# A change to a kernel

A Trainium2 kernel in raw Bass. Each change is traced through the code before it is run; then its result is given, and at the end why.

## The inputs

From the reference program:

~~~python
D_MODEL = 1024
BATCH = 1
SEQ = 512
DEPTH = 2
N_MIXERS = 2
N_LAYERS_A = (DEPTH + N_MIXERS - 1) // N_MIXERS
N_LAYERS_B = DEPTH // N_MIXERS
LRU_WIDTH = D_MODEL
LRU_HEADS = 4
LRU_HEAD_DIM = LRU_WIDTH // LRU_HEADS
CONV_WIDTH = 4
LRU_C = 8.0
MIN_RAD = 0.9
MAX_RAD = 0.999
POOL_WINDOWS = (2, 4, 8, 16)
POOL_GROUPS = len(POOL_WINDOWS)
POOL_GROUP_DIM = D_MODEL // POOL_GROUPS
D_FF = 4 * D_MODEL
N_MOD = 6
EPS = 1e-6
GRID_W = 64
HEAD_DIM = 64
NA_HEADS = 6
NA_WIN_H = 8
NA_WIN_W = 16
A_WIDTH = NA_HEADS * HEAD_DIM
MLA_HEADS = 6
MLA_Q_RANK = 256
MLA_KV_RANK = 128
MLA_NOPE = 64
MLA_ROPE = 32
MLA_QK = MLA_NOPE + MLA_ROPE
MLA_V = 64
B_WIDTH = MLA_HEADS * MLA_V
ROPE_THETA = 10000.0
Q_BLOCK = 128
CONV_GROUPS = 4
CONV_CH = CONV_GROUPS * HEAD_DIM
CONV_W = 3
C_WIDTH = CONV_CH
D_MIX = A_WIDTH + B_WIDTH + C_WIDTH
IN_SIZES = (A_WIDTH, A_WIDTH, A_WIDTH, MLA_Q_RANK, MLA_KV_RANK, MLA_ROPE, C_WIDTH, C_WIDTH, C_WIDTH)
IN_COLS = sum(IN_SIZES)
N_EXPERTS = 16
def setup_inputs(seed=0):
    out = dict(first_inputs(seed))
    for name, value in second_inputs(seed + 1).items():
        if name != "x":
            out[name + "_2"] = value
    return out
def setup_inputs(seed=0):
    import zlib
    import numpy as np
    out = dict(_drawn_inputs(seed))
    spreads = {}
    factors = {'lru_b_y': 3.88,
     'lru_b_in': 2.736,
     'lru_conv_b': 2.758,
     'lru_b_a': 8.0,
     'lru_b_x': 8.0,
     'lru_b_out': 3.597,
     'q_norm_a_2': 4.64,
     'k_norm_a_2': 5.401,
     'cq_norm_2': 4.184,
     'q_norm_b_2': 4.882,
     'k_norm_b_2': 4.885,
     'b_router_2': 5.633}
    for name, (base, spread) in spreads.items():
        noise = np.random.default_rng([zlib.crc32(name.encode()), seed]).standard_normal(out[name].shape)
        drawn = base * np.exp(spread * noise) if base else spread * noise
        out[name] = jnp.asarray(drawn.astype(out[name].dtype))
    for name, factor in factors.items():
        out[name] = (out[name] * factor).astype(out[name].dtype)
    return out
~~~

## The kernel

This version passes the check below. Parts that the changes do not touch are left out, as marked.

~~~python
from contextlib import ExitStack
import concourse.bass as bass
from concourse import mybir
F32 = mybir.dt.float32
U32 = mybir.dt.uint32
ACT = mybir.ActivationFunctionType
ALU = mybir.AluOpType
AX = mybir.AxisListType
P = 128
D = 1024
S = 512
KC = D // P
TC = S // P
FF = 4096
FC = FF // P
DEPTH = 2
EPS = 1e-6
WINDOWS = (2, 4, 8, 16)
PAD = 16
# ... lines 20 to 22 left out
RPB_H, RPB_W = 15, 31
B_HEADS, QK, NOPE, ROPE, VD = 6, 96, 64, 32, 64
QR, KVR = 256, 128
CONV = 256
EXPERTS, CAP, EFF = 16, 64, 1024
# ... lines 28 to 33 left out
G_MIX, G_FFN, G_OUT, G_CQ, G_CKV, G_CONV, G_QA, G_KA, G_QB, G_KB = 0, 8, 16, 24, 26, 27, 33, 34, 35, 36
C_ID, C_SEL, C_HM, C_COS, C_SIN, C_INV, C_N = 0, 128, 248, 256, 320, 384, 448
# ... lines 36 to 42 left out
HALF = ((0, 256), (256, 512))
# ... lines 44 to 66 left out
def program(nc, a, out):
    with ExitStack() as ctx:
# ... lines 69 to 73 left out
        def at(lo, n, pat=None, **kw):
            v = arena[:, lo:lo + n]
            return v.rearrange(pat, **kw) if pat else v
        ps = ctx.enter_context(nc.psum_tensor("ps", [P, 8, 512], F32))
        const = sb("const", [P, C_N])
        ident, sel = const[:, C_ID:C_ID + P], const[0:8 * RPB_H, C_SEL:C_SEL + 8 * RPB_H]
# ... lines 80 to 88 left out
        wr = sb("wr", [P, DEPTH, KC, EXPERTS])
        br = sb("br", [P, DEPTH, EXPERTS])
# ... lines 91 to 110 left out
        x_tok = at(24576, 4096, "p (t d) -> p t d", t=TC)
        hnT = at(36896, 4096, "p (k n) -> p k n", k=KC)
        R = 32768
        xn = at(R, 4096, "p (t d) -> p t d", t=TC)
# ... lines 115 to 143 left out
            return at(40992 + 512 * k, 512) if k < 6 else oc[:, k - 6, :]
        def natural(v):
            return v.rearrange("p (r h c) -> p h r c", r=8, c=8)
        def positions(v):
# ... lines 148 to 156 stand in the diff
        aff2 = at(R + 4672, 512)
        top_v = at(R + 5184, 128)
        top_i = at(R + 5312, 64).bitcast(U32)
        idx_f = at(R + 5376, 192)
        gperm = sb("gperm", [P, DEPTH, KC])
        gate_t = at(R + 5568, 16)
        put_i = at(R + 5584, 16).bitcast(U32)
        get_i = at(R + 5600, 16).bitcast(U32)
        get_c = [sb(f"get_c{i}", [CAP, 1], U32) for i in range(2)]
        put_c = [sb(f"put_c{i}", [P, 1], U32) for i in range(2)]
        xg = [at(R + 5632 + 1024 * i, 1024) for i in range(2)]
        xsT = [at(R + 7680 + 512 * i, 512, "p (k n) -> p k n", k=KC) for i in range(2)]
        hid = [at(R + 8704 + 512 * i, 512) for i in range(2)]
        hidt = [at(R + 9728 + 512 * i, 512) for i in range(2)]
        hT2 = [at(R + 10752 + 512 * i, 512, "p (k n) -> p k n", k=4) for i in range(2)]
        ye = [at(R + 11776 + 512 * i, 512) for i in range(2)]
        xn_dram = nc.dram_tensor("xn_rows", (S, D), F32, kind="Internal").ap()
        out_t = out.rearrange("b (t p) d -> p (b t) d", p=P)
        out_rows = out.rearrange("b t (h d) -> (b t h) d", h=2)
        names = """const_in vecB_in vecA_in vec2_in x_in
# ... lines 177 to 183 left out
          n_ss n_inv n_rstd xn_done xt_ps hn_ready gains_in
          proj_ps proj_copied conv_ps conv_copied
            c_normed ct_ps ct_copied p2_ps p2_copied
           st_T    s_ps s_max p_done pt_ps pt_copied o_ps o_done
# ... lines 188 to 194 stand in the diff
        r2_in = [sem(f"ring2_in{s}") for s in range(10)]
        r2_used = [sem(f"ring2_used{s}") for s in range(10)]
        mod_in_s = [sem(f"mod_in{i}") for i in range(3)]
        got = [sem(f"rows_got{i}") for i in range(2)]
        put = [sem(f"rows_put{i}") for i in range(2)]
        PARTS = ((0, 0, 512), (1, 0, 256), (1, 256, 512), (2, 0, 256), (3, 0, 256), (2, 256, 512), (3, 256, 512), (4, 0, 512))
        X_ORDER = ([("x", c) for c in range(KC)] + [("wo", half, c) for half in range(2) for c in range(KC)]
# ... lines 202 to 207 left out
        def sq_tile(q, k):
            u, lo, hi = PARTS[q]
            return hp[:, k, PAD:] if u == 3 else hT[:, k, lo:hi]
        F1_SPLIT, F2_SPLIT = (2, 4), (1, 0)
        F1_BASE, F2_BASE = (0, len(f1_items(F1_SPLIT[0]))), (0, len(f2_items(F2_SPLIT[0])))
        F1_BANKS = (6, 4)
        F2_BANK = ((0, 1, 2, 3, 4, 5, 0, 1, 2, 3, 4, 5), (0, 1, 2, 3, 4, 5, 0, 1))
        POOL_BANK = ((0, 1), (4, 5))
# ... lines 216 to 221 stand in the diff
        T_BANK = (5, 6, 0, 1, 2, 3, 4, 5, 6, 0, 1, 2, 3, 4, 5)
        S_BANK = (0, 1, 6)
        OUT_BANK = (7, 5) + tuple(S_BANK[n % 3] for n in range(22))
        KEYS = ((0, 192), (64, 256), (192, 256), (320, 192))
        KEY_TILES = (((0, 64, 64), (64, 128, 0)), ((0, 128, 0), (128, 128, 0)), ((0, 128, 0), (128, 128, 0)), ((0, 128, 0), (128, 64, 0)))
        V_TILE = ((3, 0), (0, 1), (1, 2), (2, 3))
        LATENT = [(1, 2 * p + hh, 2 * half + t) for p in range(3) for half in range(2) for hh in range(2) for t in range(2)]
# ... lines 229 to 247 left out
        def _(sp):
            sp.dma_start(const[:, :], a["consts"]).then_inc(sm["const_in"], 16)
            sp.dma_start(x_rows, a["x"].rearrange("b (t p) d -> p (b t) d", p=P)).then_inc(sm["x_in"], 16)
# ... lines 251 to 267 left out
            for i, key in enumerate(RING1):
                s, kind = RING1_SLOT[i], key[0]
                before = [RING1[j] for j in range(i) if RING1_SLOT[j] == s]
                if before:
                    name, value = consumed(before[-1])
                    sp.wait_ge(sm[name], value)
                w8 = ring1[s].rearrange("p (k n) -> p k n", k=KC)
                if kind == "mod":
                    sp.dma_start(ring1[s].rearrange("p (k n) -> p k n", k=4),
                                 k_rows(a["w_mod"][0], key[1] * D, (key[1] + 1) * D, 4 * key[2], 4 * key[2] + 4)).then_inc(r1_in[s], 16)
                elif kind in ("in", "y", "out"):
                    w = a["lru_w_" + kind][0]
                    sp.dma_start(w8, k_rows(w, 512 * key[1], 512 * key[1] + 512)).then_inc(r1_in[s], 16)
# ... lines 281 to 285 left out
                elif kind == "f1":
                    sp.dma_start(w8, k_rows(a["ffn_w1"][key[1]], 512 * key[2], 512 * key[2] + 512)).then_inc(r1_in[s], 16)
# ... lines 288 to 290 left out
                if key == ("f2", 0, 7):
                    sp.wait_ge(sm["mod_ps"], 12)
                    for g in range(4):
                        sp.dma_start(pool_w[:, g, :, :], a["pool_w"][0, g].rearrange("(i p) n -> p i n", p=P)).then_inc(sm["x_in"], 16)
            sp.wait_ge(sm["f2_ps"], F2_BASE[1] + 8)
            sp.wait_ge(sm["x_done"], len(X_ORDER))
            for l in range(DEPTH):
# ... lines 298 to 300 left out
                for s, c0, n in ((0, 1152, 416), (4, 1568, 384), (5, 1952, 384), (2, 384, 384), (1, 0, 384), (3, 768, 384)):
                    if l:
                        sp.wait_ge(r2_used[s], loads_before(s, LOADS))
                    sp.dma_start(ring2[s][:, 0:KC * n].rearrange("p (k n) -> p k n", k=KC), w_in[:, :, c0:c0 + n]).then_inc(r2_in[s], 16)
                    if s == 0:
                        sp.dma_start(ring2[0][:, 3328:4096], a["w_ukv_2"][l]).then_inc(r2_in[0], 16)
                        if l:
                            sp.wait_ge(sm["x_ready"], X_READY[l])
                    elif s in (1, 2):
                        sp.dma_start(ring2[s][:, 3072:3648], uq[:, s - 1, :]).then_inc(r2_in[s], 16)
                def load(n):
                    e, part = divmod(n, 6)
                    s, free, _, _ = expert_load(l, n)
                    if n >= 10:
                        sp.wait_ge(r2_used[s], free)
                    else:
# ... lines 317 to 325 stand in the diff
                    sp.dma_start(ring2[s], half.rearrange("(p k) n -> p (k n)", k=4)).then_inc(r2_in[s], 16)
                sp.wait_ge(sm["conv_ps"], 6 * l + 6)
                for i, k in enumerate((6, 0)):
                    sp.dma_start(ring2[5].rearrange("p (k n) -> p k n", k=4)[:, 2 * i:2 * i + 2], w_out[:, k:k + 2, :]).then_inc(r2_in[5], 16)
                sp.wait_ge(sm["p2_ps"], 16 * l + 16)
                sp.dma_start(ring2[0].rearrange("p (k n) -> p k n", k=4), w_out[:, 2:6, :]).then_inc(r2_in[0], 16)
# ... lines 332 to 334 left out
        def _(act):
# ... lines 336 to 340 left out
            A(small[:, 0, :], vB[:, B_C:B_C + 8], ACT.Tanh, scale=0.5).then_inc(sm["cond_t"], 1)
            def squares(q, ks=range(KC)):
                u, lo, hi = PARTS[q]
                for k in ks:
                    act.wait_ge(sm["x_done"], x_value(q, k))
                    A(sq_tile(q, k), xT[:, k, lo:hi], ACT.Square).then_inc(sm["sq_done"], 1)
            def root(q):
                u, lo, hi = PARTS[q]
                act.wait_ge(sm["inv_done"], q + 1)
                A(tmp[1][:, lo:hi], tmp[0][:, lo:hi], ACT.Sqrt).then_inc(sm["rstd_done"], 1)
            def scaled(q):
                u, lo, hi = PARTS[q]
                l, g, sh = u // 2, 5 + u, (0, 3)[u % 2]
                act.wait_ge(sm["gain_done"], u + 1)
                if u == 2:
                    act.wait_ge(sm["mod_cols"], 12)
                for k in range(KC):
                    act.wait_ge(sm["hn_part"], 8 * q + k + 1)
                    dst = hp[:, k, PAD:] if u == 2 else hT[:, k, lo:hi]
# ... lines 360 to 365 left out
            A(small[:, 2, :], small[:, 1, :], ACT.Exp, scale=-1.0).then_inc(sm["cond_t"], 1)
            A(small[:, 3, :], vA[:, 88:96], ACT.Copy, scale=0.5).then_inc(sm["lru_const"], 1)
            A(small[:, 4, :], vA[:, 96:104], ACT.Copy, scale=0.5).then_inc(sm["lru_const"], 1)
            root(0)
            for n in range(2):
                act.wait_ge(sm["mrow_ps"], 2 * n + 2)
                A(mrow[0], ps[:, 2 + 2 * n, :], ACT.Copy).then_inc(sm["mrow_sb"], 1)
# ... lines 373 to 416 left out
            for c in range(KC):
                act.wait_ge(sm["lru_T"], c + 1)
                A(xr[:, c, 0:512], xr[:, c, 0:512], ACT.Sqrt, bias=tiny[:, 0:1]).then_inc(sm["sqrt_done"], 1)
# ... lines 420 to 423 left out
            def ffn(l):
                for i, (c, lo, hi) in enumerate(f1_items(F1_SPLIT[l])):
# ... lines 426 to 429 left out
                    A(tmp[2 + i % 2][:, lo:hi], ps[:, i % F1_BANKS[l], lo:hi], ACT.Relu).then_inc(sm["relu_done"], 1)
# ... lines 431 to 452 left out
            ffn(1)
            squares(7)
            root(7)
# ... lines 456 to 474 stand in the diff
                def conv_in(c):
# ... lines 476 to 482 stand in the diff
                root(0, st[:, 24:32], st[:, 16:24])
                for c in range(4):
                    conv_in(c)
                for i in range(3):
                    act.wait_ge(sm["ct_ps"], 3 * l + i + 1)
                    A(cT[:, i, :], ps[:, i, :], ACT.Copy, scale=gain[:, G_CQ + i:G_CQ + i + 1]).then_inc(sm["ct_copied"], 1)
                for c in range(4, 6):
                    conv_in(c)
                for j in range(2):
                    act.wait_ge(sm["conv_sq"], 2 * l + j + 1)
                    A(cv[:, j, :], cv[:, 2 + j, :], ACT.Square)
                    A(oc[:, j, :], cv[:, 2 + j, :], ACT.Copy, scale=gain[:, G_OUT + 6 + j:G_OUT + 7 + j]).then_inc(sm["conv_out"], 1)
                for t in range(TC):
                    act.wait_ge(sm["proj_ps"], 12 * l + 4 + t + 1)
                    A(ktok[:, t, :], ps[:, K_BANK[t], 0:384], ACT.Copy).then_inc(sm["proj_copied"], 1)
                for t in range(TC):
                    if t == 2:
                        root(1, kr_, kinv)
                    for i in range(4):
                        g = 4 * t + i
                        act.wait_ge(sm["p2_ps"], 16 * l + g + 1)
                        src = ps[:, UP_BANK[g % 7], 0:288 if i < 2 else 384].rearrange("p (h d) -> p h d", h=3)
                        if i < 2:
                            A(qb[:, t, 3 * i:3 * i + 3, :], src, ACT.Copy).then_inc(sm["p2_copied"], 1)
# ... lines 507 to 510 left out
                for q in range(4):
                    act.wait_ge(sm["bias_ps"], 6 * l + q + 1)
                    A(bias_i.rearrange("p x (r c) -> p r x c", c=8)[:, 2 * q:2 * q + 2],
                      ps[:, BIAS_BANK[q], 0:384].rearrange("p (r x c) -> p r x c", r=2, c=8), ACT.Copy).then_inc(sm["bias_copied"], 1)
                for q in range(2):
                    act.wait_ge(sm["bias_ps"], 6 * l + 4 + q + 1)
# ... lines 517 to 519 left out
                    ins.then_inc(sm["bias_copied"], 1)
                for p in range(3):
                    act.wait_ge(sm["q_ps"], 3 * l + p + 1)
                    A(qT[:, p, :], ps[:, Q_BANK[p], :], ACT.Copy)
                    A(sqq[:, p, :], ps[:, Q_BANK[p], :], ACT.Square).then_inc(sm["q_copied"], 1)
                root(2, br_, binv)
                act.wait_ge(sm["cs_ps"], 2 * l + 2)
                for m in range(4):
                    act.wait_ge(sm["proj_ps"], 12 * l + 8 + m + 1)
                    A(va[:, m, :], ps[:, V_BANK[m], 0:384], ACT.Copy).then_inc(sm["proj_copied"], 1)
                root(3, qr_, qinv)
                for g in range(15):
                    if g < 3:
                        act.wait_ge(sm["st_T"], 15 * l + g + 1)
                        A(kT[:, g, :], ps[:, T_BANK[g], :], ACT.Copy, scale=gprod[:, 0:1]).then_inc(sm["tk_copied"], 1)
                    elif g % 2 == 0:
                        act.wait_ge(sm["st_T"], 15 * l + g + 1)
                        A(kTb[0:QK, g // 2 - 2, :], ps[0:QK, T_BANK[g], :], ACT.Copy, scale=gprod[0:QK, 1:2]).then_inc(sm["tk_copied"], 1)
                def out_pair(n):
# ... lines 539 to 543 left out
                    if n >= 2:
                        act.wait_ge(sm["t_ps"], 6 * l + n - 1)
                    A(natural(sqm[kind]), heads, ACT.Square).then_inc(sm["o_done"], 1)
                for i in range(NU + 5):
                    if i - 5 in U_LAST:
                        out_pair(U_LAST.index(i - 5))
                    if i < NU:
# ... lines 551 to 553 left out
                        if kind == 0:
                            n = KEYS[t][1]
                            for hh in range(2):
                                x = prob[i % 4][:, 256 * hh:256 * hh + n]
                                ins = A(x, x, ACT.Exp, bias=st[:, 32 + 2 * c + hh:33 + 2 * c + hh],
                                        accum_out=st[:, 40 + 2 * c + hh:41 + 2 * c + hh])
                        else:
                            ins = A(prob[i % 4], ps[:, S_BANK[i % 3], :], ACT.Exp, bias=st[:, 33 + 2 * c:34 + 2 * c],
                                    scale=br_[:, 6 * t + h:6 * t + h + 1], accum_out=st[:, 40 + 2 * c:41 + 2 * c])
                        ins.then_inc(sm["p_exp"], 1)
                    if 2 <= i < NU + 2:
# ... lines 565 to 567 left out
                        if kind == 0:
                            if j >= 6:
                                act.wait_ge(sm["o_ps"], 18 * l + O_VALUE[j - 6])
                            dst, src = probT[j // 3 % 2], ps[:, 2 + j % 2, :]
                        else:
                            g = j // 6
                            if g >= 2:
                                act.wait_ge(sm["o_ps"], 18 * l + O_VALUE[6 * g - 7])
                            dst = ptb[g % 2][:, h % 2, :, P * (t % 2):P * (t % 2) + P]
# ... lines 577 to 583 stand in the diff
                act.wait_ge(sm["lg_max"], l + 1)
                A(lg.rearrange("p t e -> p (t e)"), lg.rearrange("p t e -> p (t e)"), ACT.Exp).then_inc(sm["lg_exp"], 1)
                for e in range(EXPERTS):
                    b, n = e % 2, l * 16 + e
                    s, _, done, _ = expert_load(l, 6 * e + 1)
                    act.wait_ge(r2_used[s], done)
                    A(hidt[b], ps[:, 2 * b, :], ACT.Tanh, scale=0.5).then_inc(sm["g_tanh"], 1)
                    act.wait_ge(sm["ht_ps"], n + 1)
                    A(hT2[b].rearrange("p k n -> p (k n)"), ps[:, 4, :], ACT.Copy).then_inc(sm["ht_copied"], 1)
                for i in range(2):
                    act.wait_ge(put[i], 16 * (l + 1) * 8)
                if l == 0:
                    act.dma_start(x_tok, out_t).then_inc(sm["x_ready"], 16)
        @block.vector
        def _(dve):
# ... lines 599 to 610 left out
            V.tensor_scalar(cond_z[:, :, 0:1], small[:, 14, :].unsqueeze(2), 0.5, None, mul).then_inc(sm["cond"], 1)
# ... lines 612 to 617 left out
            def mod_columns(n):
# ... lines 619 to 622 left out
                if j in (1, 4):
# ... lines 624 to 626 left out
                    V.scalar_tensor_tensor(small[:, 5 + u, :], modc[:, 8 * n:8 * n + 8], 1.0, vA[:, g:g + 8], add, mul) \
                        .then_inc(sm["gain_done"], 1)
# ... lines 629 to 647 left out
            def mean_square(q):
                u, lo, hi = PARTS[q]
# ... lines 650 to 652 left out
            def normed(q):
                u, lo, hi = PARTS[q]
# ... lines 655 to 745 left out
            def wo(q, c):
                u, lo, hi = PARTS[q]
# ... lines 748 to 767 left out
            def ffn_out(l, i):
                c, lo, hi = f2_items(F2_SPLIT[l])[i]
# ... lines 770 to 772 left out
            def pool(half, g):
                q, win = (3, 5)[half], WINDOWS[g]
                lo, hi = HALF[half]
# ... lines 776 to 778 left out
                src = x0 = hp[:, 2 * g:2 * g + 2, :]
                w, n = 1, 0
                while w < win:
                    dst = pw[n % 2]
                    chain(V.tensor_tensor(dst[:, :, 2 * w - 1:], src[:, :, 2 * w - 1:], src[:, :, w - 1:PAD + 256 - w], add))
                    src, w, n = dst, 2 * w, n + 1
# ... lines 785 to 792 left out
            def pool_out(half, c):
                lo, hi = HALF[half]
# ... lines 795 to 873 left out
            for t in range(TC):
                for half in range(2):
                    n = 2 * t + half
                    dve.wait_ge(sm["fin_T"], n + 1)
                    ins = V.tensor_copy(x_tok[:, t, 512 * half:512 * half + 512], ps[:, n % 4, :])
                    ins.then_inc(sm["fin_copied"], 1)
            dve.wait_ge(sm["fin_copied"], 8)
            dve.wait_ge(sm["vec_T"], 3)
            V.tensor_copy(v2[:, :], ps[:, 7, 128:128 + DEPTH * VROWS]).then_inc(sm["vec_cols"], 1)
            dve.wait_ge(sm["vec_cols"], 3)
            chain(V.memset(st[:, 156:157], 0.0))
            V.tensor_copy(st[:, 157:158], st[:, 156:157]).then_inc(sm["x_ready"], 16)
# ... lines 886 to 899 stand in the diff
                V.tensor_tensor(gprod[0:HD, 1:2], gain[0:HD, G_QB:G_QB + 1], gain[0:HD, G_KB:G_KB + 1], mul)
                cos = const[:, C_COS:C_COS + 64].rearrange("p (t n) -> p t n", t=TC)
                sin = const[:, C_SIN:C_SIN + 64].rearrange("p (t n) -> p t n", t=TC)
                for i, tab in enumerate((rope_q, rope_k)):
                    g1, g2 = (qkg[:, i, l:l + 1, NOPE + 16 * n:NOPE + 16 * n + 16].to_broadcast([P, TC, 16]) for n in range(2))
# ... lines 905 to 911 left out
                V.tensor_reduce(st[:, 16:20], p3sq[:, :, 0:QR], AX.X, add)
                chain(V.tensor_reduce(st[:, 20:24], p3sq[:, :, QR:], AX.X, add))
                V.tensor_scalar(st[:, 16:20], st[:, 16:20], 1.0 / QR, EPS, mul, add)
                chain(V.tensor_scalar(st[:, 20:24], st[:, 20:24], 1.0 / KVR, EPS, mul, add))
                V.reciprocal(st[:, 16:24], st[:, 16:24]).then_inc(sm["st_inv"], 1)
# ... lines 917 to 923 left out
                dve.wait_ge(sm["st_rt"], 5 * l + 1)
                for t in range(TC):
                    V.tensor_scalar(p3[:, t, 0:QR], p3[:, t, 0:QR], st[:, 24 + t:25 + t], None, mul)
                    V.tensor_scalar(p3[:, t, QR:384], p3[:, t, QR:384], st[:, 28 + t:29 + t], None, mul).then_inc(sm["c_normed"], 1)
# ... lines 928 to 930 left out
                for j in range(2):
# ... lines 932 to 938 left out
                    V.tensor_tensor(cv[:, 2 + j, :], o, cv[:, 2 + j, :], mul).then_inc(sm["conv_sq"], 1)
                dve.wait_ge(sm["conv_sq"], 2 * l + 2)
# ... lines 941 to 946 left out
                V.reciprocal(kinv, kinv).then_inc(sm["st_inv"], 1)
                dve.wait_ge(sm["st_rt"], 5 * l + 2)
                k24 = ktok.rearrange("p t (h d) -> p (t h) d", d=HD)
                V.tensor_tensor(k24, k24, kr_.unsqueeze(2).to_broadcast([P, 24, HD]), mul).then_inc(sm["k_normed"], 1)
# ... lines 951 to 970 left out
                V.tensor_tensor(x2, ropet[2], ropet[3], add).then_inc(sm["q_normed"], 1)
# ... lines 972 to 984 left out
                V.tensor_copy(bias_3[0:HD], bias_i[0:HD, 0:18]).then_inc(sm["bias_done"], 1)
# ... lines 986 to 990 left out
                dve.wait_ge(sm["st_rt"], 5 * l + 4)
                def added(n):
                    grp, t, half = n // 8, n % 8 // 2, n % 2
                    if n == 7:
                        dve.wait_ge(sm["t_ps"], 6 * l + 6)
                        chain(V.tensor_reduce(ainv, ps[:, 7, 28:52].rearrange("p (t o) -> p t o", o=3), AX.X, add))
                        chain(V.tensor_scalar(ainv, ainv, 1.0 / A_W, EPS, mul, add))
                        V.reciprocal(ainv, ainv).then_inc(sm["st_inv"], 1)
                    if n == 8:
                        dve.wait_ge(sm["st_rt"], 5 * l + 5)
# ... lines 1001 to 1003 left out
                    if n >= 8:
                        dve.wait_ge(sm["x_added"], 24 * l + n - 7)
                    V.scalar_tensor_tensor(x, ps[:, OUT_BANK[n], :], r, x, mul, add).then_inc(sm["x_added"], 1)
                for i in range(NU + 1):
# ... lines 1008 to 1029 left out
                    if i >= 1:
# ... lines 1031 to 1035 left out
                        chain(V.reciprocal(st[:, 48 + 2 * c:48 + 2 * c + m], st[:, 40 + 2 * c:40 + 2 * c + m]))
                        for hh in range(m):
                            x = prob[j % 4] if kind else prob[j % 4][:, 256 * hh:256 * hh + KEYS[t][1]]
                            ins = V.tensor_scalar(x, x, st[:, 48 + 2 * c + hh:49 + 2 * c + hh], None, mul)
                        ins.then_inc(sm["p_done"], 1)
# ... lines 1041 to 1056 stand in the diff
                chain(V.tensor_reduce(st[:, 12:16], lg, AX.X, add))
                chain(V.reciprocal(st[:, 12:16], st[:, 12:16]))
                V.tensor_tensor(lg, lg, st[:, 12:16].unsqueeze(2).to_broadcast([P, TC, EXPERTS]), mul).then_inc(sm["aff_done"], 1)
                dve.wait_ge(sm["aff_ps"], l + 1)
                chain(V.tensor_copy(aff[0:EXPERTS], ps[0:EXPERTS, 7, :]))
                for r in range(CAP // 8):
                    src, dst = (aff, aff2) if r % 2 == 0 else (aff2, aff)
                    v8 = top_v[0:EXPERTS, 8 * r:8 * r + 8]
                    chain(V.max(v8, src[0:EXPERTS]))
                    ins = V.max_index(top_i[0:EXPERTS, 8 * r:8 * r + 8], v8, src[0:EXPERTS])
                    if r < CAP // 8 - 1:
                        ins = V.match_replace(dst[0:EXPERTS], v8, src[0:EXPERTS], -1.0)
                    chain(ins)
                V.tensor_copy(top_v[0:EXPERTS, CAP:], top_v[0:EXPERTS, 0:CAP])
                chain(V.tensor_copy(idx_f[0:EXPERTS, 128:192], top_i[0:EXPERTS]))
                row = idx_f[0:EXPERTS, 128:192]
                V.tensor_scalar(idx_f[0:EXPERTS, 0:64], row, 2.0, None, mul)
                V.tensor_scalar(idx_f[0:EXPERTS, 64:128], row, 2.0, 1.0, mul, add).then_inc(sm["idx_done"], 1)
# ... lines 1075 to 1097 left out
        def _(pe):
            mm, tr = nc.tensor.matmul, nc.tensor.transpose
            pe.wait_ge(sm["const_in"], 16)
            pe.wait_ge(sm["vecB_in"], 48)
            tr(ps[:, 5, 0:B_ROWS], vrow[0:B_ROWS, 1, :], ident[0:B_ROWS, 0:B_ROWS]).then_inc(sm["vec_T"], 1)
# ... lines 1103 to 1123 left out
            def mod_sum(n):
# ... lines 1125 to 1130 left out
                for k in range(KC):
                    src = mrow[k // 4][:, P * (k % 4):P * (k % 4) + P] if n < 2 else mod_acc[n % 2][:, P * k:P * k + P]
                    ins = mm(ps[:, 7, 8 * n + k:8 * n + k + 1], src, ones[:, 0:1], start=True, stop=True)
                ins.then_inc(sm["mod_ps"], 1)
            def norm(q):
                u, lo, hi = PARTS[q]
                pe.wait_ge(sm["sq_sum"], q)
                mm(ps[:, 6, lo:hi], ones[:, :], sq_tile(q, 0), start=True, stop=True).then_inc(sm["ss_done"], 1)
# ... lines 1139 to 1198 left out
            def wo(n, ks):
                q, c = divmod(n, KC)
                _, lo, hi = PARTS[q + 1]
# ... lines 1202 to 1222 left out
            def wp(half, g):
                lo, hi = HALF[half]
# ... lines 1225 to 1262 left out
            def ffn_out(l, i):
                c, lo, hi = f2_items(F2_SPLIT[l])[i]
# ... lines 1265 to 1288 left out
            norm(7)
# ... lines 1290 to 1292 left out
            tr(ps[:, 7, 128:128 + n], vrow[0:n, 2, :], ident[0:n, 0:n]).then_inc(sm["vec_T"], 1)
            for t in range(TC):
                for half in range(2):
                    n = 2 * t + half
                    if n >= 4:
                        pe.wait_ge(sm["fin_copied"], n - 3)
                    for k in range(4):
                        pe.wait_ge(sm["fin_done"], 4 * half + k + 1)
                        ins = tr(ps[:, n % 4, P * k:P * k + P], hT[:, 4 * half + k, P * t:P * t + P], ident)
# ... lines 1302 to 1321 stand in the diff
                def weights(s, n):
                    return landed(s, IN_LANDS[s])[:, 0:KC * n].rearrange("p (k n) -> p k n", k=KC)
                def token_rows(out_ps, cols, w):
                    for k in range(KC):
                        ins = mm(out_ps, hnT[:, k, cols:cols + out_ps.shape[0]], w[:, k, :], start=(k == 0), stop=(k == KC - 1))
                    return ins
                def features(bank, w, c0):
# ... lines 1329 to 1336 stand in the diff
                def conv_in(c):
                    s, j = divmod(CONV_I[c], 3)
                    if c >= 4:
                        pe.wait_ge(sm["conv_copied"], 6 * l + c - 3)
# ... lines 1341 to 1344 left out
                for i in range(3):
                    for t in range(TC):
                        ins = tr(ps[:, i, P * t:P * t + P], p3[:, t, P * i:P * i + P], ident)
# ... lines 1348 to 1355 left out
                pe.wait_ge(sm["conv_out"], 2 * l + 2)
# ... lines 1357 to 1359 left out
                ins.then_inc(sm["cs_ps"], 1)
# ... lines 1361 to 1378 left out
                pe.wait_ge(sm["tbl_in"], 256 * (l + 1))
# ... lines 1380 to 1473 left out
                def turned(i):
# ... lines 1475 to 1481 left out
                    if kind == 0:
                        for hh in range(2):
                            for kt, (lo, n, row) in enumerate(KEY_TILES[t]):
                                dst, src = ps[row:row + n, bank, 256 * hh + P * kt:256 * hh + P * kt + P], prob[i % 4][:, 256 * hh + lo:256 * hh + lo + n]
# ... lines 1486 to 1490 left out
                def values(i):
# ... lines 1492 to 1509 left out
                    else:
                        g, half = i // 6, t // 2
# ... lines 1512 to 1516 left out
                def pair_sums(n):
# ... lines 1518 to 1522 left out
                    ins.then_inc(sm["t_ps"], 1)
                def wout(n):
                    grp, t, half = n // 8, n % 8 // 2, n % 2
                    if n == 0:
                        pe.wait_ge(sm["st_inv"], 5 * l + 4)
# ... lines 1528 to 1531 left out
                    else:
                        pe.wait_ge(sm["x_added"], 24 * l + n - 2)
# ... lines 1534 to 1553 left out
                    if i >= NU:
                        wout(i - NU + 2)
                pair_sums(4)
                wout(6)
# ... lines 1558 to 1569 stand in the diff
                ins.then_inc(sm["aff_ps"], 1)
                pe.wait_ge(sm["idx_done"], l + 1)
                tr(ps[:, 6, 64:80], top_v[0:EXPERTS, :], ident[0:EXPERTS, 0:EXPERTS])
                tr(ps[:, 6, 80:96], idx_f[0:EXPERTS, 0:128], ident[0:EXPERTS, 0:EXPERTS])
                tr(ps[0:CAP, 6, 96:112], idx_f[0:EXPERTS, 128:192], ident[0:EXPERTS, 0:EXPERTS]).then_inc(sm["idx_ps"], 1)
                pe.wait_ge(sm["idx_cols"], l + 1)
                for e in range(EXPERTS):
# ... lines 1577 to 1580 left out
                    for k in range(KC):
                        q, kk = divmod(k, 4)
                        src = xg[b][0:CAP, 512 * q:512 * q + 512].rearrange("c (p k) -> c k p", k=4)[:, kk, :]
                        ins = tr(ps[:, 5, CAP * k:CAP * k + CAP], src, ident[0:CAP, 0:CAP])
# ... lines 1585 to 1671 left out
                    G.tensor_copy(get_c[b][:, :], get_i[0:CAP, e:e + 1]).then_inc(sm["col_set"], 1)
# ... lines 1673 to 1677 left out
                    G.tensor_copy(put_c[b][:, :], put_i[:, e:e + 1]).then_inc(sm["col_set"], 1)
# ... lines 1679 to 1693 left out
def constants():
# ... lines 1695 to 1702 left out
    half = ROPE // 2
# ... lines 1704 to 1734 left out
~~~

## The check

Each version is built for the chip and then run in the instruction-level simulator with its race detector on. The run must end, and the outputs must be finite and agree with the reference within bounds. A version can fail by a data race, a semaphore race, a deadlock, NaN or inf, wrong values, a read of memory that it has not written, or a refusal by the build. The simulator fills memory that was never written with NaN and refuses most reads of bytes that still belong to an earlier tile. The race detector takes semaphore waits and drains, with what follows from them, as order. Queue order serves between TensorE's matmuls and transposes, except in the row-tile case below; on another engine it does not order a compute instruction's write after an earlier compute instruction's read, whatever the distance. It also counts as data races, when nothing orders them, two engines on one PSUM bank and 32-partition quadrant, reads included; two matmuls from different row tiles of one tiling mode into one bank and quadrant; and two Pool instructions in which different Q7 cores both read or both write the same 16 partitions, the cores being counted from each operand's start partition. A wait on an engine's compute instruction covers its earlier compute instructions. Most reads of SBUF or PSUM bytes last written under another tensor's name are refused, padding included.

## Change 1, to the kernel above

~~~diff
--- before.py
+++ after.py
@@ -148,9 +148,9 @@
             return v.rearrange("p (h r c) -> p r h c", r=8, c=8)
         def grid(v):
             return v.rearrange("p (r h c) -> p r h c", r=8, c=8)
-        W = R + 11776
+        W = 44576
         wr_l = at(W, KC * EXPERTS, "p (k e) -> p k e", k=KC)
-        lg_T = at(W + 128, 512)
+        xT_r = [at(38912 + 1024 * i, 1024) for i in range(2)]
         lg = at(R + 4096, 64, "p (t e) -> p t e", t=TC)
         st = sb("st", [P, 160])
         aff = at(R + 4160, 512)
@@ -188,7 +188,7 @@
                wout_ps x_added acc_saved xn_saved
           lg_ps lg_max lg_exp aff_done aff_ps idx_done idx_ps idx_cols
           xst_ps xs_ready  g_tanh  hid_done ht_ps ht_copied  ye_done
-          dve_step  gain_done  col_set fin_copied     lt_sb tbl_in conv_sq conv_out cs_ps st_inv st_rt k_normed q_normed q_ps q_copied bias_ps bias_copied bias_done
+          dve_step  gain_done  col_set fin_copied      tbl_in conv_sq conv_out cs_ps st_inv st_rt k_normed q_normed q_ps q_copied bias_ps bias_copied bias_done wr_set xl_ready
           tk_copied tq_copied s_half sc_done p_exp t_ps pool_step""".split()
         sm = {n: sem(n) for n in names}
         r1_in = [sem(f"ring1_in{s}") for s in range(4)]
@@ -216,6 +216,7 @@
         WO_BANK = (2, 3, 4, 5, 0, 1)
         MOD_AT = {(0, 19): 5, (0, 26): 6, (0, 34): 7, (0, 100): 8, (0, 102): 9, (0, 103): 10, (0, 105): 11}
         X_READY = (16, 32)
+        X_BANK = (2, 4)
         CONV_I = (0, 4, 2, 1, 5, 3)
         K_BANK, UP_BANK, BIAS_BANK = (3, 0, 1, 2), (4, 5, 6, 0, 1, 2, 3), (6, 0, 1, 2, 3, 4)
         Q_BANK, V_BANK = (5, 6, 0), (1, 2, 3, 4)
@@ -317,9 +318,10 @@
                         name, value = {0: ("wout_ps", 24 * l + 24), 1: ("q_ps", 3 * l + 3), 2: ("p2_ps", 16 * l + 16),
                                        3: ("o_ps", 18 * l + 18), 4: ("sc_done", 12 * l + 12), 5: ("wout_ps", 24 * l + 16),
                                        6: ("acc_saved", 16 * l + 16), 7: ("wout_ps", 24 * l + 8),
-                                       8: ("t_ps", 6 * l + 6), 9: ("xt_ps", 16 * l + 16)}[s]
+                                       8: ("t_ps", 6 * l + 6), 9: ("xn_saved", 16 * l + 16)}[s]
                         sp.wait_ge(sm[name], value)
-                        if s == 9:
+                        if s == 6:
+                            sp.wait_ge(sm["xt_ps"], 16 * l + 16)
                             sp.wait_ge(sm["xn_saved"], 16 * l + 16)
                     w = a[("w_gate_2", "w_up_2", "w_down_2")[part // 2]][l, e]
                     half = w[512 * (part % 2):512 * (part % 2) + 512, :]
@@ -456,19 +458,33 @@
             for l in range(DEPTH):
                 act.wait_ge(sm["x_ready"], X_READY[l])
                 gain = v2[:, l * VROWS:l * VROWS + VROWS]
-                def norm2(w):
+                def norm():
                     for t in range(TC):
-                        if w == 1:
-                            act.wait_ge(sm["x_added"], 24 * l + 18 + 2 * t)
                         A(xn[:, t, :], x_tok[:, t, :], ACT.Square, accum_out=st[:, t:t + 1]).then_inc(sm["n_ss"], 1)
-                    act.wait_ge(sm["n_inv"], l * 2 + (w + 1))
+                    act.wait_ge(sm["n_inv"], 4 * l + 1)
                     A(st[:, 8:12], st[:, 4:8], ACT.Sqrt).then_inc(sm["n_rstd"], 1)
                     for k in range(KC):
-                        act.wait_ge(sm["xt_ps"], l * 16 + (8 * w + k + 1))
-                        dst, src = hnT[:, k, :], ps[:, 4 + k % 2, :]
-                        if w == 0:
-                            dst, src = positions(dst), grid(src)
-                        A(dst, src, ACT.Copy, scale=gain[:, (G_MIX, G_FFN)[w] + k:(G_MIX, G_FFN)[w] + k + 1]).then_inc(sm["hn_ready"], 1)
+                        act.wait_ge(sm["xt_ps"], 16 * l + k + 1)
+                        A(positions(hnT[:, k, :]), grid(ps[:, 4 + k % 2, :]), ACT.Copy, scale=gain[:, G_MIX + k:G_MIX + k + 1]) \
+                            .then_inc(sm["hn_ready"], 1)
+                def router_square(t):
+                    if t < 3:
+                        act.wait_ge(sm["x_added"], 24 * l + 18 + 2 * t)
+                        A(xn[:, t, :], x_tok[:, t, :], ACT.Square, accum_out=st[:, t:t + 1]).then_inc(sm["n_ss"], 1)
+                        return
+                    for half, c in ((0, 3), (1, 15)):
+                        act.wait_ge(sm["x_added"], 24 * l + 23 + half)
+                        A(xn[:, t, 512 * half:512 * half + 512], x_tok[:, t, 512 * half:512 * half + 512], ACT.Square,
+                          accum_out=st[:, c:c + 1]).then_inc(sm["n_ss"], 1)
+                def router_root(i, lo, hi):
+                    act.wait_ge(sm["n_inv"], 4 * l + 2 + i)
+                    A(st[:, 8 + lo:8 + hi], st[:, 4 + lo:4 + hi], ACT.Sqrt).then_inc(sm["n_rstd"], 1)
+                def router_turned(t):
+                    for half in range(2):
+                        act.wait_ge(sm["xt_ps"], 16 * l + 9 + 2 * t + half)
+                        if t == 2:
+                            act.wait_ge(sm["lg_ps"], 4 * l + 1)
+                        A(xT_r[t % 2][:, 512 * half:512 * half + 512], ps[:, X_BANK[t % 2] + half, :], ACT.Copy).then_inc(sm["hn_ready"], 1)
                 def root(i, out_r, inv):
                     act.wait_ge(sm["st_inv"], 5 * l + i + 1)
                     A(out_r, inv, ACT.Sqrt).then_inc(sm["st_rt"], 1)
@@ -476,7 +492,7 @@
                     act.wait_ge(sm["conv_ps"], 6 * l + c + 1)
                     A(natural(cv[:, CONV_I[c], :]), ps[:, 4 + c % 4, :].rearrange("p (h r c) -> p h r c", r=8, c=8), ACT.Copy) \
                         .then_inc(sm["conv_copied"], 1)
-                norm2(0)
+                norm()
                 for t in range(TC):
                     act.wait_ge(sm["proj_ps"], 12 * l + t + 1)
                     A(p3[:, t, :], ps[:, t, 0:416], ACT.Copy).then_inc(sm["proj_copied"], 1)
@@ -577,7 +593,16 @@
                             src = ps[:, 2 + j % 2, :].rearrange("p (k n) -> p k n", k=TC)
                         A(dst, src, ACT.Copy).then_inc(sm["pt_copied"], 1)
                 root(4, ar_, ainv)
-                norm2(1)
+                router_square(0)
+                router_turned(0)
+                router_root(0, 0, 1)
+                router_square(1)
+                router_turned(1)
+                router_root(1, 1, 2)
+                router_square(2)
+                router_turned(2)
+                router_square(3)
+                router_root(2, 2, 4)
                 act.dma_start(out_t, x_tok).then_inc(sm["acc_saved"], 16)
                 act.wait_ge(sm["xn_done"], l * 8 + 8)
                 act.dma_start(xn_dram.rearrange("(t p) d -> p t d", p=P), xn).then_inc(sm["xn_saved"], 16)
@@ -886,14 +911,12 @@
             for l in range(DEPTH):
                 dve.wait_ge(sm["x_ready"], X_READY[l])
                 gain = v2[:, l * VROWS:l * VROWS + VROWS]
-                def norm2(w):
-                    dve.wait_ge(sm["n_ss"], l * 8 + (4 * w + 4))
-                    chain(V.tensor_scalar(st[:, 4:8], st[:, 0:4], 1.0 / D, EPS, mul, add))
-                    V.reciprocal(st[:, 4:8], st[:, 4:8]).then_inc(sm["n_inv"], 1)
-                    dve.wait_ge(sm["n_rstd"], l * 2 + (w + 1))
-                    for t in range(TC):
-                        V.tensor_scalar(xn[:, t, :], x_tok[:, t, :], st[:, 8 + t:9 + t], None, mul).then_inc(sm["xn_done"], 1)
-                norm2(0)
+                dve.wait_ge(sm["n_ss"], 9 * l + 4)
+                chain(V.tensor_scalar(st[:, 4:8], st[:, 0:4], 1.0 / D, EPS, mul, add))
+                V.reciprocal(st[:, 4:8], st[:, 4:8]).then_inc(sm["n_inv"], 1)
+                dve.wait_ge(sm["n_rstd"], 4 * l + 1)
+                for t in range(TC):
+                    V.tensor_scalar(xn[:, t, :], x_tok[:, t, :], st[:, 8 + t:9 + t], None, mul).then_inc(sm["xn_done"], 1)
                 dve.wait_ge(sm["gains_in"], 16 * 10)
                 V.memset(gprod[HD:P, 1:2], 1.0)
                 V.tensor_tensor(gprod[:, 0:1], gain[:, G_QA:G_QA + 1], gain[:, G_KA:G_KA + 1], mul)
@@ -1041,16 +1064,39 @@
                     if i == 3:
                         added(0)
                         added(1)
+                def router_inverse(i, lo, hi):
+                    dve.wait_ge(sm["n_ss"], 9 * l + 5 + i + (hi - lo) // 2 * 2)
+                    if hi == TC:
+                        chain(V.tensor_tensor(st[:, 3:4], st[:, 3:4], st[:, 15:16], add))
+                    chain(V.tensor_scalar(st[:, 4 + lo:4 + hi], st[:, lo:hi], 1.0 / D, EPS, mul, add))
+                    V.reciprocal(st[:, 4 + lo:4 + hi], st[:, 4 + lo:4 + hi]).then_inc(sm["n_inv"], 1)
+                def router_rows(t):
+                    dve.wait_ge(sm["n_rstd"], 4 * l + 2 + min(t, 2))
+                    V.tensor_scalar(xn[:, t, :], x_tok[:, t, :], st[:, 8 + t:9 + t], None, mul).then_inc(sm["xn_done"], 1)
+                def router_logits(t):
+                    dve.wait_ge(sm["lg_ps"], 4 * l + t + 1)
+                    src = ps[:, 1, 0:16] if t == 3 else ps[:, 7, 64 + 16 * t:80 + 16 * t]
+                    return V.scalar_tensor_tensor(lg[:, t, :], src, st[:, 8 + t:9 + t], br[:, l, :], mul, add)
                 for n in range(2, 24):
                     added(n)
-                chain(V.tensor_copy(wr_l.rearrange("p k e -> p (k e)"),
-                                    wr[:, l, :, :].rearrange("p k e -> p (k e)")))
-                norm2(1)
-                dve.wait_ge(sm["lg_ps"], l * 2 + 1)
-                V.tensor_copy(lg_T[0:EXPERTS], ps[0:EXPERTS, 6, :]).then_inc(sm["lt_sb"], 1)
-                dve.wait_ge(sm["lg_ps"], l * 2 + 2)
-                b = br[:, l:l + 1, :].to_broadcast([P, TC, EXPERTS])
-                chain(V.tensor_tensor(lg, ps[:, 7, 0:64].rearrange("p (t e) -> p t e", t=TC), b, add))
+                    if n == 8:
+                        V.tensor_tensor(wr_l, wr[:, l, :, :], gain[:, G_FFN:G_FFN + KC].unsqueeze(2).to_broadcast([P, KC, EXPERTS]), mul) \
+                            .then_inc(sm["wr_set"], 1)
+                    if n in (19, 21):
+                        router_inverse((n - 19) // 2, (n - 19) // 2, (n - 17) // 2)
+                    elif n in (20, 22):
+                        router_rows((n - 20) // 2)
+                for half in range(2):
+                    dve.wait_ge(sm["xt_ps"], 16 * l + 15 + half)
+                    if half == 0:
+                        dve.wait_ge(sm["lg_ps"], 4 * l + 2)
+                    V.tensor_copy(xT_r[1][:, 512 * half:512 * half + 512], ps[:, X_BANK[1] + half, :]).then_inc(sm["xl_ready"], 1)
+                router_inverse(2, 2, 4)
+                router_rows(2)
+                router_rows(3)
+                for t in range(TC):
+                    ins = router_logits(t)
+                chain(ins)
                 chain(V.tensor_reduce(st[:, 12:16], lg, AX.X, ALU.max))
                 V.tensor_tensor(lg, lg, st[:, 12:16].unsqueeze(2).to_broadcast([P, TC, EXPERTS]), sub).then_inc(sm["lg_max"], 1)
                 dve.wait_ge(sm["lg_exp"], l + 1)
@@ -1302,20 +1348,32 @@
                     ins.then_inc(sm["fin_T"], 1)
             pe.wait_ge(sm["gains_in"], 16 * 10)
             for l in range(DEPTH):
-                def norm2(w):
-                    pe.wait_ge(sm["xn_done"], l * 8 + (4 * w + 4))
-                    for k in range(KC + w):
+                def norm():
+                    pe.wait_ge(sm["xn_done"], 8 * l + 4)
+                    for k in range(KC):
                         if k >= 2:
-                            pe.wait_ge(sm["hn_ready"], l * 16 + (8 * w + k - 1))
-                        if k < KC:
-                            for t in range(TC):
-                                ins = tr(ps[:, 4 + k % 2, P * t:P * t + P], xn[:, t, P * k:P * k + P], ident)
-                            ins.then_inc(sm["xt_ps"], 1)
-                        if w == 1 and k >= 1:
-                            pe.wait_ge(sm["hn_ready"], l * 16 + (8 + k))
-                            ins = mm(ps[0:EXPERTS, 6, :], wr_l[:, k - 1, :], hnT[:, k - 1, :], start=(k == 1), stop=(k == KC))
-                    if w == 1:
-                        ins.then_inc(sm["lg_ps"], 1)
+                            pe.wait_ge(sm["hn_ready"], 14 * l + k - 1)
+                        for t in range(TC):
+                            ins = tr(ps[:, 4 + k % 2, P * t:P * t + P], xn[:, t, P * k:P * k + P], ident)
+                        ins.then_inc(sm["xt_ps"], 1)
+                def router_turned(t):
+                    for half in range(2):
+                        pe.wait_ge(sm["x_added"], 24 * l + 17 + 2 * t + half)
+                        if t >= 2:
+                            pe.wait_ge(sm["hn_ready"], 14 * l + 9 + 2 * (t - 2) + half)
+                        for k in range(4):
+                            ins = tr(ps[:, X_BANK[t % 2] + half, P * k:P * k + P], x_tok[:, t, 512 * half + P * k:512 * half + P * k + P], ident)
+                        ins.then_inc(sm["xt_ps"], 1)
+                def router_logits(t):
+                    dst = ps[:, 1, 0:16] if t == 3 else ps[:, 7, 64 + 16 * t:80 + 16 * t]
+                    for k in range(KC):
+                        if k % 4 == 0:
+                            if t < 3:
+                                pe.wait_ge(sm["hn_ready"], 14 * l + 9 + 2 * t + k // 4)
+                            else:
+                                pe.wait_ge(sm["xl_ready"], 2 * l + 1 + k // 4)
+                        ins = mm(dst, xT_r[t % 2][:, P * k:P * k + P], wr_l[:, k, :], start=(k == 0), stop=(k == KC - 1))
+                    ins.then_inc(sm["lg_ps"], 1)
                 def landed(s, n):
                     pe.wait_ge(r2_in[s], 16 * (l * (R2_LANDS[s] + loads_before(s, LOADS)) + n))
                     return ring2[s]
@@ -1329,8 +1387,8 @@
                     for k in range(KC):
                         ins = mm(ps[:, bank, :], w[:, k, c0:c0 + P], hnT[:, k, :], start=(k == 0), stop=(k == KC - 1))
                     return ins
-                norm2(0)
-                pe.wait_ge(sm["hn_ready"], l * 16 + 8)
+                norm()
+                pe.wait_ge(sm["hn_ready"], 14 * l + 8)
                 w = weights(0, 416)
                 for t in range(TC):
                     token_rows(ps[:, t, 0:416], P * t, w).then_inc(sm["proj_ps"], 1)
@@ -1558,12 +1616,15 @@
                 pair_sums(5)
                 for n in range(7, 24):
                     wout(n)
-                norm2(1)
-                pe.wait_ge(sm["lt_sb"], l + 1)
-                for t in range(TC):
-                    ins = tr(ps[:, 7, EXPERTS * t:EXPERTS * t + EXPERTS], lg_T[0:EXPERTS, P * t:P * t + P],
-                             ident[0:EXPERTS, 0:EXPERTS])
-                ins.then_inc(sm["lg_ps"], 1)
+                    if n == 18:
+                        pe.wait_ge(sm["wr_set"], l + 1)
+                    if n in (18, 20, 22):
+                        router_turned((n - 18) // 2)
+                    elif n in (19, 21):
+                        router_logits((n - 19) // 2)
+                router_turned(3)
+                router_logits(2)
+                router_logits(3)
                 pe.wait_ge(sm["aff_done"], l + 1)
                 for t in range(TC):
                     ins = tr(ps[0:EXPERTS, 7, P * t:P * t + P], lg[:, t, :], ident)
~~~

### Trace

1. The diff in order.
- Memory: `wr_l` moves from 44544 to 44576, taking 44576..44704. `lg_T` goes. `xT_r` is added at 38912..39936 and 39936..40960.
- Names: `lt_sb` goes; `wr_set` and `xl_ready` are added. `X_BANK = (2, 4)`.
- SP: slot 9 waits on `xn_saved`; slot 6 waits on `acc_saved`, `xt_ps` and `xn_saved`.
- ACT: `norm2(1)` becomes `router_square`, `router_root` and `router_turned`.
- DVE: `norm2` is inlined. The router pieces sit inside and after the `added` loop, and `wr_l` is scaled by the gain at n = 8.
- PE: raw `x_tok` is transposed into banks 2..5. Logits go to bank 7 columns 64..112 for t = 0..2, and to bank 1 for t = 3.

2. Do the counts agree per layer?
- `n_ss`: 4 + 3 + 2 = 9. `router_inverse` waits 9l + 5, 6, and for i = 2, 5 + 2 + 2 = 9.
- `n_inv`: 1 + 3 = 4. The roots wait 4l + 2, 3, 4.
- `n_rstd`: 4. The rows wait 2, 3, 4, 4.
- `hn_ready`: 8 + 6 = 14, since t = 3 is copied by DVE under `xl_ready` (2 per layer).
- `xt_ps`: 8 + 8 = 16. `xn_done`: 8. `lg_ps`: 4.
For l = 1, `norm` at k = 2 waits `hn_ready` 15, which is 14 + the first copy. All agree.

3. Do the queues deadlock? PE runs wout(18), turned(0), wout(19), logits(0), wout(20), turned(1), wout(21), logits(1), wout(22), turned(2), wout(23), turned(3), logits(2), logits(3).
- turned(0) waits `x_added` 17 and 18, both supplied by outputs up to wout(17).
- logits(0) waits `hn_ready` 9 and 10, from ACT turned(0), which follows square(0) at `x_added` 18.
- ACT root(0) needs `n_inv` 2. DVE gives it after added(19), and wout(19) precedes logits(0).
- logits(1) needs `hn_ready` 11 and 12. ACT reaches that copy after square(1) at `x_added` 20, before root(1).
- turned(3) needs `x_added` 23 and 24. wout(23) is already issued.
- logits(3) needs `xl_ready`. The DVE copies wait `xt_ps` 15 and 16 and `lg_ps` 2, all earlier on PE.
No cycle appears.

4. Are the `xT_r` buffers and transpose banks reused safely?
- `xT_r[0]` is rewritten at t = 2 after `act.wait_ge(sm["lg_ps"], 4 * l + 1)`, so logits(0) has read it.
- `xT_r[1]` is rewritten by DVE after `lg_ps` 4l + 2, so logits(1) has read it.
- Banks 2 and 3 are rewritten by turned(2) after `hn_ready` 9 and 10; banks 4 and 5 by turned(3) after 11 and 12. Each half has its own bank, so the ACT read of half 0 does not meet the PE write of half 1.
These close. Besides the printed `hnT` at 36896..40992, other tensors of the attention phase over 38912..40960 and 44576..44704 are in omitted lines.

5. Is bank 1 free for logits(3)? `OUT_BANK[n]` is `S_BANK[(n-2) % 3]` for n ≥ 2: n = 21 uses bank 1, n = 22 bank 6, n = 23 bank 0. turned(3) has waited `x_added` 24l + 24, so added(21) has finished with bank 1. Closed.

6. Are statistics and values right? Row 3 squares land in st[:, 3] and st[:, 15]. They are summed by a chained add before the scale; st[:, 12:16] is overwritten only afterwards, by DVE past that chain. The logits are x·(wr·gain), times rstd, plus bias, which equals the former normalised product. Feature P*k + p matches `gain` column G_FFN + k and `wr[p, l, k]`. `wr_l` is written before `wr_set`, which PE waits for at n = 18. The values close.

7. Is slot reuse covered? x_tok starts at 24576 = 6 · 4096, consistent with slot 6. Its readers are PE turned (`xt_ps` 16), the `acc_saved` DMA, and the DVE rows (behind `xn_saved` through `xn_done` 8). PE no longer reads xn in the router, so `xn_saved` suffices for slot 9 if that slot is xn; the ring layout is omitted. ACT reaches both DMAs without needing an expert load.

8. Can PE and DVE meet in bank 7? PE writes with `ps[:, 7, 64 + 16 * t:80 + 16 * t]` for t = 0, 1, 2, over all 128 partitions. DVE reads the same slices in `router_logits(t)` after `dve.wait_ge(sm["lg_ps"], 4 * l + t + 1)`. For l = 0, t = 0 that wait is 1, and it is 2 for t = 1. PE's logits(2) raises `lg_ps` to 3. Neither DVE read of t = 0 or t = 1 waits for 3.

9. Does an earlier wait put DVE behind logits(2) by another route? The DVE waits before its `router_logits(0)`:
- `xt_ps` 16l + 15 and 16: PE turned(3), issued before logits(2).
- `lg_ps` 4l + 2: logits(1), also before.
- `n_ss` 9l + 9: ACT square(3). ACT's queue before it holds turned(2), which waits `xt_ps` 14 and `lg_ps` 1; neither includes logits(2).
- `n_rstd` 4l + 4: ACT root(2), behind `n_inv` 4 from DVE itself.
None carries the completion of logits(2).

10. Is the opposite order forced? PE's logits(2) waits `hn_ready` 14l + 13 and 14, ACT copies of turned(2). Before it PE has waited `x_added` 24. DVE signals nothing after `router_logits(0)` that PE awaits before logits(2); `xl_ready` gates only logits(3) and comes before DVE's reads. So eight matmuls into bank 7 at columns 96..112 and the DVE reads at 64..80 and 80..96 stand unordered. The columns are disjoint, but the Trainium skill's PSUM page states that collisions are by bank × quadrant, not by address, and every quadrant is used by both. The check counts this as a data race.

11. Does timing excuse it? DVE has two bank copies, the inverse, ACT's root and two 1024-wide row scalings before its first logit read, so logits(2) will often be done by then. That is likelihood, not order; only a wait or drain counts. Giving t = 3 its own bank separates PE's logits(3) from these reads, but not logits(2).

12. Are the other bank 7 uses ordered? The pair-sum columns 28..52 are read in added(7), before turned(0)'s wait of `x_added` 17. The affinity transposes into bank 7 wait `aff_done`, after all DVE logit reads. DVE's bank 1 read waits `lg_ps` 4. These close, leaving only the pair in steps 8 to 10.

13. Weighing. Counts, progress, arithmetic and buffer reuse hold on the printed lines. The one fault found is the unordered meeting in PSUM bank 7: PE's logits(2) writes against the DVE reads of t = 0 and t = 1, in layer 0 already. The missing order exists on every schedule; actual overlap is only possible. The forecast is a data race report of the bank-conflict kind. The remaining doubt is whether the detector flags a pair that the simulated times keep apart.

Verdict before the run: it fails with a data race (chance of passing: 23 in 100).

### Result

The version failed with a data race.

~~~text
PsumBankConflict: PSUM bank conflict (core 0): DVE READ(ps) and the earlier PE WRITE(ps) both use PSUM bank 7, partitions 0-31, and nothing orders them: the earlier instruction is PE instruction #2662 and engine DVE is only synchronized with PE instructions through #2654.
Prior Instruction I-8497 :  PE Matmult out=[dt.float32@ps_set+3680:[[4096, 128], [1, 16]]] in=[dt.float32@arena_set+44688:[[50176, 128], [1, 16]], dt.float32@arena_set+39808:[[50176, 128], [1, 128]]] start_tensor_calc=False stop_tensor_calc=True tile_size=(128, 128) tile_position=(0, 0)  update:S[lg_ps]++1
Current Instruction I-3992 : DVE TensorScalarPtr wait:S[lg_ps]>=1 out=[dt.float32@arena_set+36864:[[50176, 128], [1, 16]]] in=[dt.float32@ps_set+3648:[[4096, 128], [1, 16]], dt.float32@st_set+8:[[160, 128], [1, 1]], dt.float32@br_set:[[32, 128], [1, 16]]] op0=AluOpType.mult reverse0=False op1=AluOpType.add reverse1=False apply_transpose=False is_tensor_scalar_addr=False is_scalar_tensor_tensor=True is_tensor_tensor_scan=False negate_second_output=False 
~~~

## Trying a fix

Steps 8 to 10 found this pair. PE #2662, writing at 3680 (bank 7, column 96), ends logits(2) and updates `lg_ps`. I-3992 is the DVE read for t = 0 at 3648 (column 64) with `lg_ps` >= 1; turned(3) likely ends at #2654. Reads t = 0 and 1 need count 3.

~~~diff
--- before.py
+++ after.py
@@ -1075,5 +1075,5 @@
                     V.tensor_scalar(xn[:, t, :], x_tok[:, t, :], st[:, 8 + t:9 + t], None, mul).then_inc(sm["xn_done"], 1)
                 def router_logits(t):
-                    dve.wait_ge(sm["lg_ps"], 4 * l + t + 1)
+                    dve.wait_ge(sm["lg_ps"], 4 * l + max(t, 2) + 1)
                     src = ps[:, 1, 0:16] if t == 3 else ps[:, 7, 64 + 16 * t:80 + 16 * t]
                     return V.scalar_tensor_tensor(lg[:, t, :], src, st[:, 8 + t:9 + t], br[:, l, :], mul, add)
~~~

Count 4l + 3 comes from PE's logits(2), so all bank 7 reads follow its last write there; logits(3) uses bank 1 and its read still waits for 4l + 4. No cycle arises: logits(2) needs ACT's turned(2), which precedes these reads without needing them. No count or space changes. The remaining risk is a second fault in omitted lines, such as the earlier users of 38912..40960 or of slot 9. Chance of passing: 82 in 100.

The patched version passed the check.

The run confirms that this one wait closes the reported pair and that no further fault shows under this check; the patched version was not run on a chip. The patch cures the fault. It gives up only the chance for DVE's reads of t = 0 and t = 1 to run beside logits(2), and keeps the rest of the change. One wait for 4l + 3 before DVE's loop over `router_logits` would serve as well.

## Why change 1 failed

The deciding rule stands in the check's description and on the Trainium skill's PSUM page: two engines are kept apart by bank and 32-partition quadrant, not by address. Before the change, DVE read the logits from bank 7 only after `lg_ps` l·2 + 2, which PE raised once all four transposes were done.

On a chip, the skill page has an overlap of a TensorE write and a VectorE read there raise `PSUM_COLLISION` and spoil reads; whether the times meet was not run.

The trace in hindsight. Steps 8 to 10 decided it and hold: they named the bank and both early reads, and showed that no wait carries logits(2). Step 7's list of `x_tok` readers leaves out ACT's `router_square` reads. They are covered too, since `n_ss` 9l + 9 puts them before the last DVE rows and so before `xn_saved`. The result settles step 13's doubt: the checker flags the pair for want of an order, and its message gives no times. It names only the t = 0 read; the patched version covers t = 1 as well. Steps 4 and 7 left open other arena tensors and the ring layout; the patched version keeps those placements, and its pass shows no fault there under this check.

To carry over. When one joined result is split into pieces that are signalled one by one but share a PSUM bank, check each early read against the later pieces' writes to that bank and quadrant, not only against the piece being read.
